# A change to a kernel

A Trainium2 kernel in Tile. Each change is traced through the code before it is run; then its result is given, and at the end why.

## The inputs

From the reference program:

~~~python
D_MODEL = 1024
BATCH = 1
SEQ = 256
DEPTH = 2
HEAD_DIM = 64
NA_HEADS = 8
NA_WIDTH = NA_HEADS * HEAD_DIM
GRID_W = 64
NA_KH_MAX = 8
NA_KW = 16
NA_QCOLS = 16
NA_KCOLS = NA_QCOLS + NA_KW
SW_HEADS = 8
SW_KV_HEADS = 2
SW_GROUP = SW_HEADS // SW_KV_HEADS
SW_WIDTH = SW_HEADS * HEAD_DIM
SW_KV_WIDTH = SW_KV_HEADS * HEAD_DIM
SW_WINDOW = 128
SW_BLOCK = 128
ROT_DIM = HEAD_DIM // 4
ROPE_THETA = 500000.0
OFF_QNA = NA_WIDTH
OFF_KNA = 2 * NA_WIDTH
OFF_VNA = 3 * NA_WIDTH
OFF_QSW = OFF_VNA + SW_WIDTH
OFF_KSW = OFF_QSW + SW_KV_WIDTH
OFF_VSW = OFF_KSW + SW_KV_WIDTH
N_BRANCHES = 2
PROJ_COLS = OFF_VSW + N_BRANCHES * D_MODEL
D_FF_DENSE = 2816
N_EXPERTS = 8
TOP_K = 2
D_FF_EXPERT = 3584
N_DENSE_LAYERS = (DEPTH + 1) // 2
N_MOE_LAYERS = DEPTH // 2
DEEPNORM_ALPHA = (2 * DEPTH) ** 0.25
DEEPNORM_BETA = (8 * DEPTH) ** -0.25
LN_EPS = 1e-5
NEG_INF = -1e30
kernel_name = "hybrid_natten_swa_moe_deepnorm"
~~~

The reference program's inputs, by name, type and shape:

~~~text
x: float32 [1, 256, 1024]
emb_ln_g: float32 [1024]
emb_ln_b: float32 [1024]
w_in: float32 [2, 1024, 4352]
b_gate: float32 [2, 2048]
na_rpb: float32 [2, 8, 15, 31]
sw_sink: float32 [2, 8]
w_branch_na: float32 [2, 512, 1024]
w_branch_sw: float32 [2, 512, 1024]
w_out: float32 [2, 1024, 1024]
ln1_g: float32 [2, 1024]
ln1_b: float32 [2, 1024]
ffn_w_gate: float32 [1, 1024, 2816]
ffn_w_up: float32 [1, 1024, 2816]
ffn_w_down: float32 [1, 2816, 1024]
moe_router: float32 [1, 1024, 8]
moe_w_gate: float32 [1, 8, 1024, 3584]
moe_w_up: float32 [1, 8, 1024, 3584]
moe_w_down: float32 [1, 8, 3584, 1024]
ln2_g: float32 [2, 1024]
ln2_b: float32 [2, 1024]
~~~

## The kernel

This version passes the check below.

~~~python
import math
from contextlib import ExitStack
import numpy as np
import concourse.bass as bass
import concourse.tile as tile
from concourse import mybir
from concourse.bass import ds
from concourse._compat import with_exitstack
F32 = mybir.dt.float32
F32R = mybir.dt.float32r
I32 = mybir.dt.int32
AF = mybir.ActivationFunctionType
OP = mybir.AluOpType
AX = mybir.AxisListType
S, D, DEPTH = 256, 1024, 2
KC = D // 128
HD = 64
NH = 8
GRID_W, NA_KW = 64, 16
PROJ = 4352
FD, FE, NE = 2816, 3584, 8
ALPHA = (2 * DEPTH) ** 0.25
EPS = 1e-5
NEG = -1e30
RPB_R, RPB_C = 15, 31
SLOTS = 128
C_COS, C_SIN, C_SWM, C_NAM, C_TRI, C_IOTA, C_ID, C_J, C_LOW, C_END = np.cumsum(
    [0, 16, 16, 512, 64, 128, 128, 128, 128, 64]).tolist()
def make_consts():
    c = np.zeros((128, C_END), np.float32)
    inv = np.float32(1.0) / (np.float32(500000.0) ** (np.arange(0, 16, 2, dtype=np.float32) / np.float32(16)))
    ang = np.arange(S, dtype=np.float32)[:, None] * inv[None, :].astype(np.float32)
    c[:, C_COS:C_SIN] = np.cos(ang).reshape(2, 128, 8).transpose(1, 0, 2).reshape(128, 16)
    c[:, C_SIN:C_SWM] = np.sin(ang).reshape(2, 128, 8).transpose(1, 0, 2).reshape(128, 16)
    q = np.arange(S)[:, None]
    k = np.arange(S)[None, :]
    m = np.where(np.abs(q - k) <= 128, 0.0, NEG).astype(np.float32)
    c[:, C_SWM:C_NAM] = m.reshape(2, 128, S).transpose(1, 0, 2).reshape(128, 512)
    qc = GRID_W - 1 - np.arange(128)[:, None] % GRID_W
    kc = np.arange(GRID_W)[None, :]
    st = np.clip(qc - NA_KW // 2, 0, GRID_W - NA_KW)
    c[:, C_NAM:C_TRI] = np.where((kc >= st) & (kc < st + NA_KW), 0.0, NEG)
    p = np.arange(128)
    c[:, C_TRI:C_IOTA] = (p[:, None] < p[None, :])
    c[:, C_IOTA:C_ID] = p[None, :] + 1
    c[:, C_ID:C_J] = np.eye(128)
    c[p, C_J + p + 63 - 2 * (p % 64)] = 1.0
    c[:, C_LOW:C_END] = (np.arange(8)[None, :] < np.arange(8)[:, None]).reshape(1, 64)
    return c
@with_exitstack
def tile_encoder(ctx: ExitStack, tc: tile.TileContext, x_in, emb_g, emb_b, w_in, b_gate, na_rpb, sw_sink,
                 w_bna, w_bsw, w_out, ln1_g, ln1_b, ffn_g, ffn_u, ffn_d, router, moe_g, moe_u, moe_d,
                 ln2_g, ln2_b, pcol_in, consts_in, out):
    nc = tc.nc
    pe, act, dve, pool = nc.tensor, nc.scalar, nc.vector, nc.gpsimd
    cp = ctx.enter_context(tc.tile_pool(name="consts", bufs=1))
    wp = ctx.enter_context(tc.tile_pool(name="weights", bufs=4))
    xp = ctx.enter_context(tc.tile_pool(name="xres", bufs=1))
    sp = ctx.enter_context(tc.tile_pool(name="small", bufs=4))
    pp = ctx.enter_context(tc.tile_pool(name="psum", bufs=4, space=bass.MemoryType.PSUM))
    def mm_bank():
        return pp.tile([128, 512], F32, tag="mm", name="mm")
    def acc_bank(i):
        return pp.tile([128, 512], F32, tag=f"a{i}", name=f"a{i}", bufs=1)
    flip = [0]
    def tr_bank():
        flip[0] ^= 1
        return acc_bank(2 + flip[0])
    def y_bank():
        flip[0] ^= 1
        return acc_bank(flip[0])
    xt = xp.tile([128, 2, D], F32, name="x")
    xsrc = x_in[0].rearrange("(t p) d -> p t d", p=128)
    nc.sync.dma_start(xt[:, 0], xsrc[:, 0])
    act.dma_start(xt[:, 1], xsrc[:, 1])
    cst = cp.tile([128, C_END], F32, name="cst")
    nc.sync.dma_start(cst, consts_in)
    pcol = cp.tile([128, 96], F32, name="pcol")
    act.dma_start(pcol, pcol_in)
    ident = cst[:, C_ID:C_J]
    rev = cst[:, C_J:C_LOW]
    tri = cst[:, C_TRI:C_IOTA]
    iota = cst[:, C_IOTA:C_ID]
    low = cst[:, C_LOW:C_END].rearrange("p (e f) -> p e f", e=NE)
    cos = cst[:, C_COS:C_SIN].rearrange("p (t f) -> p t f", t=2)
    sin = cst[:, C_SIN:C_SWM].rearrange("p (t f) -> p t f", t=2)
    swm = cst[:, C_SWM:C_NAM].rearrange("p (t k) -> p t k", t=2)
    nam = cst[:, C_NAM:C_TRI]
    sinks = cp.tile([128, DEPTH, NH], F32, name="sinks")
    pool.dma_start(sinks, sw_sink.rearrange("l h -> (l h)").partition_broadcast(128))
    revr = cp.tile([128, 128], F32R, name="revr")
    dve.tensor_copy(revr, rev)
    eps = cp.tile([128, 1], F32, name="eps")
    dve.memset(eps, EPS)
    hold = []
    def hold_back(n, a, v):
        hold[:] = [n, a.ins, v.ins]
    def load_w(src, a, b):
        raw = wp.tile([128, 2048], F32, tag="raw", name="raw")[:, :a * b].rearrange("p (a b) -> p a b", a=a)
        nc.sync.dma_start(raw, src)
        hi = wp.tile([128, 2048], F32R, tag="hi", name="hi")[:, :a * b].rearrange("p (a b) -> p a b", a=a)
        lo = wp.tile([128, 2048], F32R, tag="lo", name="lo")[:, :a * b].rearrange("p (a b) -> p a b", a=a)
        behind, after = hold and hold[0] <= 0, hold[1:]
        if hold:
            hold[0] -= 1
            if hold[0] < -8:
                hold.clear()
        with ExitStack() as es:
            if behind:
                es.enter_context(tc.issue_after(after[0]))
            act.activation(hi, raw, AF.Copy)
        with ExitStack() as es:
            if behind:
                es.enter_context(tc.issue_after(after[1]))
            dve.tensor_sub(lo, raw, hi)
        return hi, lo
    def mm3(o, lh, ll, rh, rl, first, last):
        pe.matmul(o, lh, rh, start=first, stop=False)
        pe.matmul(o, lh, rl, start=False, stop=False)
        pe.matmul(o, ll, rh, start=False, stop=last)
    def ln_stats(v):
        st = sp.tile([128, 2, 6], F32, name="bnst")
        mv = sp.tile([128, 2], F32, name="bnmv")
        rs = sp.tile([128, 1], F32, name="bnrs")
        for i in range(2):
            dve.bn_stats(st[:, i], v[:, i * 512:(i + 1) * 512])
        dve.bn_aggr(mv, st)
        act.activation(rs, mv[:, 1:2], AF.Sqrt, bias=eps)
        dve.reciprocal(rs, rs)
        return mv[:, 0:1], rs
    def ln_norm(v):
        mean, rs = ln_stats(v)
        dve.tensor_scalar(v, v, mean, rs, op0=OP.subtract, op1=OP.mult)
    def bcast(v):
        g = xp.tile([128, D], F32, tag="gb", name="gb", bufs=1)
        pool.dma_start(g, v.partition_broadcast(128))
        return g
    def ln_apply(x, gsrc, bsrc, eng):
        g = bcast(gsrc)
        for t in range(2):
            eng.tensor_mul(x[:, t], x[:, t], g)
        b = bcast(bsrc)
        for t in range(2):
            eng.tensor_add(x[:, t], x[:, t], b)
    def ln_col(ln, c):
        return pcol[:, ln * 16 + c:ln * 16 + c + 1], pcol[:, ln * 16 + 8 + c:ln * 16 + 9 + c]
    def to_xT(x, ln, full=None):
        if full is None:
            hi = xp.tile([128, KC, S], F32R, tag="xTh", name="xTh")
            lo = xp.tile([128, KC, S], F32R, tag="xTl", name="xTl")
        for c2 in range(KC // 2):
            ps = mm_bank().rearrange("p (c s) -> p c s", c=2)
            for t in range(2):
                for i in range(2):
                    c = 2 * c2 + i
                    pe.transpose(ps[:, i, t * 128:(t + 1) * 128], x[:, t, c * 128:(c + 1) * 128], ident)
            if full is not None:
                f = full[:, 2 * c2:2 * c2 + 2]
            else:
                f = sp.tile([128, 2, S], F32, tag="xTf", name="xTf", bufs=2)
            for i in range(2):
                c = 2 * c2 + i
                g, b = ln_col(ln, c)
                if full is not None and i:
                    dve.tensor_scalar(f[:, i], ps[:, i], g, b, op0=OP.mult, op1=OP.add)
                else:
                    a = act.activation(f[:, i], ps[:, i], AF.Identity, bias=b, scale=g)
            if full is None:
                dve.tensor_copy(hi[:, 2 * c2:2 * c2 + 2], f)
                v = dve.tensor_sub(lo[:, 2 * c2:2 * c2 + 2], f, hi[:, 2 * c2:2 * c2 + 2])
        if full is None:
            hold_back(2, a, v)
            return hi, lo
    def residual(x, accs):
        for t in range(2):
            for n in range(2):
                sl = x[:, t, n * 512:(n + 1) * 512]
                dve.scalar_tensor_tensor(sl, sl, ALPHA, accs[2 * t + n], op0=OP.mult, op1=OP.add)
            ln_norm(x[:, t])
    def mixer(l, xh, xl, x, mp):
        win = w_in[l].rearrange("(c p) n -> p c n", p=128)
        def proj_x(c0, n, evict):
            pss = [mm_bank() for _ in range(2)]
            for kh in range(2):
                wh, wl = load_w(win[:, kh * 4:kh * 4 + 4, c0:c0 + n], 4, n)
                for t in range(2):
                    for k in range(4):
                        c = kh * 4 + k
                        tk = slice(t * 128, (t + 1) * 128)
                        mm3(pss[t][:, :n], xh[:, c, tk], xl[:, c, tk], wh[:, k], wl[:, k], c == 0, c == 7)
            for t in range(2):
                evict(t, pss[t][:, :n])
        def proj_w(c0, evict):
            wh, wl = load_w(win[:, :, c0:c0 + 256], 8, 256)
            ps = mm_bank().rearrange("p (m s) -> p m s", m=2)
            for m in range(2):
                for c in range(KC):
                    cs = slice(m * 128, (m + 1) * 128)
                    mm3(ps[:, m], wh[:, c, cs], wl[:, c, cs], xh[:, c], xl[:, c], c == 0, c == 7)
            evict(ps)
        qksw = mp.tile([128, 2, 10, HD], F32, tag="qksw", name="qksw")
        vsw = mp.tile([128, 2, 2, HD], F32, name="vsw")
        vna = mp.tile([128, 2, NH, HD], F32, name="vna")
        qkT = mp.tile([128, 2, 4, S], F32, tag="qkT", name="qkT")
        qsT = mp.tile([128, 4, S], F32, name="qsT")
        ksT = mp.tile([128, 2, S], F32, name="ksT")
        gl = mp.tile([128, 16, S], F32, name="gl")
        def ev_kv(t, ps):
            act.activation(qksw[:, t, 8:10].rearrange("p h d -> p (h d)"), ps[:, :128], AF.Copy)
            act.activation(vsw[:, t].rearrange("p h d -> p (h d)"), ps[:, 128:256], AF.Copy)
        def ev_q(t, ps):
            act.activation(qksw[:, t, 0:8].rearrange("p h d -> p (h d)"), ps, AF.Copy, scale=0.125)
        proj_x(2048, 256, ev_kv)
        proj_x(1536, 512, ev_q)
        x1, x2 = qksw[:, :, :, 0:8], qksw[:, :, :, 8:16]
        cb = cos[:, :, None, :].to_broadcast([128, 2, 10, 8])
        sb = sin[:, :, None, :].to_broadcast([128, 2, 10, 8])
        rope = mp.tile([128, 3, 2, 10, 8], F32, tag="pt", name="rope", bufs=2)
        ra, rb, rc = (rope[:, i] for i in range(3))
        dve.tensor_mul(ra, x1, cb)
        dve.tensor_mul(rb, x2, sb)
        dve.tensor_mul(rc, x1, sb)
        dve.tensor_sub(x1, ra, rb)
        dve.tensor_mul(ra, x2, cb)
        dve.tensor_add(x2, ra, rc)
        kdup = mp.tile([128, 2, 2, 2, HD], F32, tag="pt", name="kdup", bufs=2)
        for i in range(2):
            dve.tensor_copy(kdup[:, :, :, i], qksw[:, :, 8:10])
        for c2 in range(3):
            ps = tr_bank().rearrange("p (c s) -> p c s", c=2)
            for i in range(2):
                for t in range(2):
                    ts = slice(t * 128, (t + 1) * 128)
                    src = qksw[:, t, 4 * c2 + 2 * i:4 * c2 + 2 * i + 2] if c2 < 2 else kdup[:, t, i]
                    pe.transpose(ps[:, i, ts], src.rearrange("p h d -> p (h d)"), ident)
            act.activation(qsT[:, 2 * c2:2 * c2 + 2] if c2 < 2 else ksT, ps, AF.Copy)
        def attend(c, qT, kT, v, sc, add, sink):
            nm = sp.tile([128, 4], F32, name="nm")
            src = []
            if add is None:
                nbh = mp.tile([128, 2, 2, S], F32R, tag="qksw", name="nbh")
            for i in range(2):
                pr = slice(i * 64, (i + 1) * 64)
                ps = mm_bank().rearrange("p (t s) -> p t s", t=2)
                if add is None:
                    nbl = sp.tile([128, 2, S], F32R, tag="xTf", name="nbl", bufs=2)
                    act.activation(nbh[:, i], sc[:, i], AF.Copy)
                    dve.tensor_sub(nbl, sc[:, i], nbh[:, i])
                    pe.matmul(ps, revr, nbh[:, i], start=True, stop=False)
                    pe.matmul(ps, revr, nbl, start=False, stop=False)
                for qt in range(2):
                    pe.matmul(ps[:, qt], qT[pr, qt * 128:(qt + 1) * 128], kT[pr], start=add is not None,
                              stop=add is not None or qt == 1)
                if add is None:
                    dve.reduce_max(nm[:, 2 * i:2 * i + 2], ps, axis=AX.X)
                    src += [ps[:, 0], ps[:, 1]]
                else:
                    dve.tensor_add(sc[:, i], ps, add)
            sc4 = sc.rearrange("p i t s -> p (i t) s")
            den = sp.tile([128, 4], F32, name="den")
            rec = sp.tile([128, 4], F32, name="rec")
            if add is not None:
                src = [sc4[:, j] for j in range(4)]
                dve.reduce_max(nm, sc4, axis=AX.X)
            if sink is not None:
                sk = sink.to_broadcast([128, 2, 2])
                dve.tensor_tensor(nm.rearrange("p (i t) -> p i t", i=2), nm.rearrange("p (i t) -> p i t", i=2), sk,
                                  op=OP.max)
            dve.tensor_scalar(nm, nm, -1.0, None, op0=OP.mult)
            for j in range(4):
                act.activation(sc4[:, j], src[j], AF.Exp, bias=nm[:, j:j + 1], accum_out=den[:, j:j + 1])
            if sink is not None:
                es = sp.tile([128, 4], F32, name="es")
                dve.tensor_tensor(es.rearrange("p (i t) -> p i t", i=2), nm.rearrange("p (i t) -> p i t", i=2), sk,
                                  op=OP.add)
                act.activation(es, es, AF.Exp)
                dve.tensor_add(den, den, es)
            dve.reciprocal(rec, den)
            dve.tensor_mul(sc4, sc4, rec[:, :, None].to_broadcast([128, 4, S]))
            yb = y_bank()[:, :S]
            pts = []
            for i in range(2):
                ps = tr_bank().rearrange("p (k s) -> p k s", k=2)
                for kc in range(2):
                    for qt in range(2):
                        pe.transpose(ps[:, kc, qt * 128:(qt + 1) * 128], sc[:, i, qt, kc * 128:(kc + 1) * 128], ident)
                pt = mp.tile([128, 2, S], F32, tag="pt", name="pt", bufs=2)
                act.activation(pt, ps, AF.Copy)
                pts.append(pt)
            for kc in range(2):
                for i in range(2):
                    pe.matmul(yb[i * 64:(i + 1) * 64], v(kc, i), pts[i][:, kc], start=kc == 0, stop=kc == 1)
            return yb
        def split_y(yb, yh, yl):
            act.activation(yh, yb, AF.Copy)
            dve.tensor_sub(yl, yb, yh)
        swh = mp.tile([128, 4, S], F32R, name="swh")
        swl = mp.tile([128, 4, S], F32R, name="swl")
        nah = mp.tile([128, 4, S], F32R, name="nah")
        nal = mp.tile([128, 4, S], F32R, name="nal")
        def sw_pair(c):
            sc = mp.tile([128, 2, 2, S], F32, tag="sc", name="sc", bufs=3)
            yb = attend(c, qsT[:, c], ksT[:, c // 2], lambda kc, i: vsw[:, kc, c // 2], sc, swm,
                        sinks[:, l, 2 * c:2 * c + 2, None])
            split_y(yb, swh[:, c], swl[:, c])
        def na_bias(c):
            sc = mp.tile([128, 2, 2, S], F32, tag="sc", name="nb", bufs=3)
            for qt in range(2):
                for r in range(2):
                    for i in range(2):
                        off = ((l * NH + 2 * c + i) * RPB_R + 7 - 2 * qt - r) * RPB_C + 15 - 63
                        src = bass.AP(tensor=na_rpb.tensor, offset=na_rpb.offset + off,
                                      ap=[[1, 64], [RPB_C, 4], [1, 64]])
                        pool.dma_start(sc[r * 64:(r + 1) * 64, i, qt].rearrange("p (k c) -> p k c", k=4), src)
            v = sc.rearrange("p i t (k c) -> p (i t k) c", k=4)
            pool.tensor_add(v, v, nam[:, None, :].to_broadcast([128, 16, 64]))
            return sc
        def na_pair(c, sc):
            yb = attend(c, qkT[:, 0, c], qkT[:, 1, c], lambda kc, i: vna[:, kc, 2 * c + i], sc, None, None)
            split_y(yb, nah[:, c], nal[:, c])
        nbs = {0: na_bias(0), 1: na_bias(1)}
        def ev_vna(t, ps):
            act.activation(vna[:, t].rearrange("p h d -> p (h d)"), ps, AF.Copy)
        sw_pair(0)
        proj_x(1024, 512, ev_vna)
        for c in range(4):
            if c:
                sw_pair(c)
            proj_w(c * 256, lambda ps, c=c: act.activation(
                qkT[:, c // 2, 2 * (c % 2):2 * (c % 2) + 2], ps, AF.Copy, scale=0.125 if c < 2 else 1.0))
        for j in range(8):
            if j % 2 == 0:
                c = j // 2
                na_pair(c, nbs.pop(c))
                if c < 2:
                    nbs[c + 2] = na_bias(c + 2)
            def ev_gate(ps, j=j):
                for m in range(2):
                    act.activation(gl[:, 2 * j + m], ps[:, m], AF.Identity,
                                   bias=pcol[:, 64 + l * 16 + 2 * j + m:65 + l * 16 + 2 * j + m])
            proj_w(2304 + j * 256, ev_gate)
        for i in range(2):
            sl = gl[:, 8 * i:8 * i + 8]
            act.activation(sl, sl, AF.Sigmoid)
        gl2 = gl.rearrange("p (b m) s -> p b m s", b=2)
        mh = xp.tile([128, KC, S], F32R, tag="xTh", name="mh")
        ml = xp.tile([128, KC, S], F32R, tag="xTl", name="ml")
        for n in range(2):
            ws = [load_w(wb[l].rearrange("(c p) n -> p c n", p=128)[:, :, n * 512:(n + 1) * 512], 4, 512)
                  for wb in (w_bna, w_bsw)]
            for mi in range(4):
                m = n * 4 + mi
                cs = slice(mi * 128, (mi + 1) * 128)
                ps = mm_bank().rearrange("p (b s) -> p b s", b=2)
                for b, (yh, yl) in enumerate(((nah, nal), (swh, swl))):
                    wh, wl = ws[b]
                    for c in range(4):
                        mm3(ps[:, b], wh[:, c, cs], wl[:, c, cs], yh[:, c], yl[:, c], c == 0, c == 3)
                tm = mp.tile([128, 2, S], F32, tag="pt", name="tm", bufs=2)
                dve.tensor_mul(tm, ps, gl2[:, :, m])
                dve.tensor_add(tm[:, 0], tm[:, 0], tm[:, 1])
                act.activation(mh[:, m], tm[:, 0], AF.Copy)
                dve.tensor_sub(ml[:, m], tm[:, 0], mh[:, m])
        wo = w_out[l].rearrange("(c p) n -> p c n", p=128)
        wos = [[load_w(wo[:, kh * 4:kh * 4 + 4, n * 512:(n + 1) * 512], 4, 512) for kh in range(2)] for n in range(2)]
        accs = [acc_bank(i) for i in range(4)]
        for t in range(2):
            tk = slice(t * 128, (t + 1) * 128)
            for n in range(2):
                for c in range(KC):
                    wh, wl = wos[n][c // 4]
                    mm3(accs[2 * t + n], mh[:, c, tk], ml[:, c, tk], wh[:, c % 4], wl[:, c % 4], c == 0, c == 7)
        residual(x, accs)
    def dense_ffn(x, xh, xl, fp):
        wg = ffn_g[0].rearrange("(c p) n -> p c n", p=128)
        wu = ffn_u[0].rearrange("(c p) n -> p c n", p=128)
        wd = ffn_d[0].rearrange("(c p) n -> p c n", p=128)
        accs = [acc_bank(i) for i in range(4)]
        NJ = FD // 256
        for j in range(NJ):
            gh, gl = load_w(wg[:, :, j * 256:(j + 1) * 256], 8, 256)
            uh, ul = load_w(wu[:, :, j * 256:(j + 1) * 256], 8, 256)
            hh = fp.tile([128, 2, S], F32R, name="hh", bufs=3)
            hl = fp.tile([128, 2, S], F32R, name="hl", bufs=3)
            for m in range(2):
                cs = slice(m * 128, (m + 1) * 128)
                ps = mm_bank().rearrange("p (b s) -> p b s", b=2)
                for b, (wh, wl) in enumerate(((gh, gl), (uh, ul))):
                    for c in range(KC):
                        mm3(ps[:, b], wh[:, c, cs], wl[:, c, cs], xh[:, c], xl[:, c], c == 0, c == 7)
                h = fp.tile([128, S], F32, name="h", bufs=3)
                act.activation(h, ps[:, 0], AF.Silu)
                dve.tensor_mul(h, h, ps[:, 1])
                act.activation(hh[:, m], h, AF.Copy)
                dve.tensor_sub(hl[:, m], h, hh[:, m])
            dh, dl = load_w(wd[:, 2 * j:2 * j + 2], 2, 1024)
            for t in range(2):
                tk = slice(t * 128, (t + 1) * 128)
                for n in range(2):
                    ns = slice(n * 512, (n + 1) * 512)
                    for m in range(2):
                        mm3(accs[2 * t + n], hh[:, m, tk], hl[:, m, tk], dh[:, m, ns], dl[:, m, ns],
                            j == 0 and m == 0, j == NJ - 1 and m == 1)
        residual(x, accs)
    for t in range(2):
        ln_norm(xt[:, t])
    xh, xl = to_xT(xt, 0)
    ln_apply(xt, emb_g, emb_b, pool)
    with tc.tile_pool(name="mix0", bufs=1) as mp:
        mixer(0, xh, xl, xt, mp)
    xh, xl = to_xT(xt, 1)
    ln_apply(xt, ln1_g[0], ln1_b[0], pool)
    with tc.tile_pool(name="ffn0", bufs=1) as fp:
        dense_ffn(xt, xh, xl, fp)
    xh, xl = to_xT(xt, 2)
    ln_apply(xt, ln2_g[0], ln2_b[0], pool)
    with tc.tile_pool(name="mix1", bufs=1) as mp:
        mixer(1, xh, xl, xt, mp)
    ep = ctx.enter_context(tc.tile_pool(name="moe", bufs=1))
    wr = ep.tile([128, KC, 32], F32, name="wr")
    pool.memset(wr, 0.0)
    pool.dma_start(wr[:, :, 0:NE], router[0].rearrange("(c p) e -> p c e", p=128))
    ones = ep.tile([128, 128], F32, name="ones")
    pool.memset(ones, 1.0)
    xth = ep.tile([128, 2, D], F32R, name="xth")
    xtl = ep.tile([128, 2, D], F32R, name="xtl")
    for t in range(2):
        act.activation(xth[:, t], xt[:, t], AF.Copy)
        dve.tensor_sub(xtl[:, t], xt[:, t], xth[:, t])
    xfull = xp.tile([128, KC, S], F32, tag="xTh", name="xfull")
    to_xT(xt, 3, full=xfull)
    ps = mm_bank()
    for c in range(KC):
        r = slice(32 * (c % 4), 32 * (c % 4) + 32)
        pe.matmul(ps[r, :S], wr[:, c], xfull[:, c], start=c < 4, stop=c >= 4)
    lgT = ep.tile([128, S], F32, name="lgT")
    dve.tensor_copy(lgT, ps[:, :S])
    ps = tr_bank().rearrange("p (t g e) -> p t g e", t=4, g=4)
    for t in range(2):
        pe.transpose(ps[:, t].rearrange("p g e -> p (g e)"), lgT[:, t * 128:(t + 1) * 128], ident)
    lg = ep.tile([128, 2, NE], F32, name="lg")
    dve.tensor_reduce(lg, ps[:, 0:2, :, 0:NE].rearrange("p t g e -> p t e g"), axis=AX.X, op=OP.add)
    gt = ep.tile([128, 2, NE, NE], F32, name="gt")
    eq = ep.tile([128, 2, NE, NE], F32, name="eq")
    this = lg[:, :, :, None].to_broadcast([128, 2, NE, NE])
    other = lg[:, :, None, :].to_broadcast([128, 2, NE, NE])
    dve.tensor_tensor(eq, other, this, op=OP.is_equal)
    dve.tensor_tensor(gt, other, this, op=OP.is_gt)
    dve.tensor_tensor(eq, eq, low[:, None].to_broadcast([128, 2, NE, NE]), op=OP.mult)
    dve.tensor_add(gt, gt, eq)
    rank = ep.tile([128, 2, NE], F32, name="rank")
    dve.tensor_reduce(rank, gt, axis=AX.X, op=OP.add)
    A = ep.tile([128, 2, NE], F32, name="A")
    dve.tensor_scalar(A, rank, 1.5, None, op0=OP.is_lt)
    ps = mm_bank()
    pe.matmul(ps[:, 0:8], tri, A[:, 0], start=True, stop=True)
    pe.matmul(ps[:, 8:16], ones, A[:, 0], start=True, stop=False)
    pe.matmul(ps[:, 8:16], tri, A[:, 1], start=False, stop=True)
    pe.matmul(ps[:, 16:24], ones, A[:, 0], start=True, stop=False)
    pe.matmul(ps[:, 16:24], ones, A[:, 1], start=False, stop=True)
    pos = ep.tile([128, 2, NE], F32, name="pos")
    dve.scalar_tensor_tensor(pos, ps[:, :16].rearrange("p (t e) -> p t e", t=2), 1.0, A, op0=OP.add, op1=OP.mult)
    cnt_f = ep.tile([128, NE], F32, name="cnt_f")
    act.activation(cnt_f, ps[:, 16:24], AF.Copy)
    def route_weights():
        oh = [ep.tile([128, 2, NE], F32, name=f"oh{i}") for i in range(2)]
        v = [ep.tile([128, 2], F32, name=f"v{i}") for i in range(2)]
        tmp = ep.tile([128, 2, NE], F32, name="rt_tmp")
        for i in range(2):
            dve.tensor_scalar(oh[i], rank, float(i), None, op0=OP.is_equal)
            dve.tensor_mul(tmp, oh[i], lg)
            dve.reduce_sum(v[i], tmp, axis=AX.X)
        w1 = ep.tile([128, 2], F32, name="w1")
        e2 = v[1]
        dve.tensor_sub(e2, v[1], v[0])
        act.activation(e2, e2, AF.Exp)
        dve.tensor_scalar(w1, e2, 1.0, None, op0=OP.add)
        dve.reciprocal(w1, w1)
        dve.tensor_mul(e2, e2, w1)
        comb = ep.tile([128, 2, NE], F32, name="comb")
        dve.tensor_mul(comb, oh[0], w1[:, :, None].to_broadcast([128, 2, NE]))
        dve.tensor_mul(tmp, oh[1], e2[:, :, None].to_broadcast([128, 2, NE]))
        dve.tensor_add(comb, comb, tmp)
        cmax = ep.tile([128, 1], F32, name="cmax")
        dve.reduce_max(cmax, cnt_f, axis=AX.X)
        cmi = ep.tile([128, 1], I32, name="cmi")
        dve.tensor_copy(cmi, cmax)
        return comb, cmi
    def gather(S_sel, n):
        gh = xp.tile([128, KC, 256], F32R, tag="xTh", name="geh")[:, :, :n]
        gl = xp.tile([128, KC, 256], F32R, tag="xTl", name="gel")[:, :, :n]
        for c2 in range(KC // 2):
            cs = slice(2 * c2, 2 * c2 + 2)
            ps = mm_bank().rearrange("p (c s) -> p c s", c=2)[:, :, :n]
            f = sp.tile([128, 2, S], F32, tag="xTf", name="gef", bufs=2)[:, :, :n]
            for i in range(2):
                c = 2 * c2 + i
                for k, src in enumerate((xth, xtl)):
                    for t in range(2):
                        pe.matmul(ps[:, i], src[:, t, c * 128:(c + 1) * 128], S_sel[:, t], start=k + t == 0,
                                  stop=k + t == 2)
                g, b = ln_col(3, c)
                act.activation(f[:, i], ps[:, i], AF.Identity, bias=b, scale=g)
            dve.tensor_copy(gh[:, cs], f)
            dve.tensor_sub(gl[:, cs], f, gh[:, cs])
        return gh, gl
    def select(S_sel, sl, pcols, base):
        for t in range(2):
            if base:
                dve.tensor_scalar(S_sel[:, t, sl], iota, float(base), pcols(t), op0=OP.add, op1=OP.is_equal)
            else:
                dve.tensor_scalar(S_sel[:, t, sl], iota, pcols(t), None, op0=OP.is_equal)
    NJ = FE // 512
    def expert_start(S_sel):
        ST = ep.tile([128, S], F32R, name="ST", bufs=2)
        ps = tr_bank()
        for t in range(2):
            pe.transpose(ps[:, t * 128:(t + 1) * 128], S_sel[:, t].bitcast(F32), ident)
        dve.tensor_copy(ST, ps[:, :S])
        return ST
    def gate_up(wg, wu, gh, gl, j):
        pss = []
        for w in (wg, wu):
            ps = mm_bank()
            for kh in range(2):
                wh, wl = load_w(w[:, kh * 4:kh * 4 + 4, j * 512:(j + 1) * 512], 4, 512)
                for k in range(4):
                    c = kh * 4 + k
                    mm3(ps, gh[:, c], gl[:, c], wh[:, k], wl[:, k], c == 0, c == 7)
            pss.append(ps)
        h = ep.tile([128, 512], F32, name="eh", bufs=2)
        act.activation(h, pss[0], AF.Silu)
        dve.tensor_mul(h, h, pss[1])
        return h
    def h_split(h):
        ps = tr_bank()
        for m in range(4):
            pe.transpose(ps[:, m * 128:(m + 1) * 128], h[:, m * 128:(m + 1) * 128], ident)
        hh = ep.tile([128, 512], F32R, tag="ehh", name="ehh", bufs=3)
        hl = ep.tile([128, 512], F32R, tag="ehl", name="ehl", bufs=3)
        act.activation(hh, ps, AF.Copy)
        dve.tensor_sub(hl, ps, hh)
        return hh, hl
    def down(wd, hh, hl, yb, j):
        for dhf in range(2):
            dh, dl = load_w(wd[:, 4 * j + 2 * dhf:4 * j + 2 * dhf + 2], 2, 1024)
            for k in range(2):
                m = 2 * dhf + k
                ms = slice(m * 128, (m + 1) * 128)
                for n in range(2):
                    ns = slice(n * 512, (n + 1) * 512)
                    mm3(yb[n], hh[:, ms], hl[:, ms], dh[:, k, ns], dl[:, k, ns],
                        j == 0 and m == 0, j == NJ - 1 and m == 3)
    def expert_end(ST, yb, ccols):
        ys = []
        for n in range(2):
            yh = ep.tile([128, 512], F32R, tag="ehh", name="yeh", bufs=3)
            yl = ep.tile([128, 512], F32R, tag="ehl", name="yel", bufs=3)
            act.activation(yh, yb[n], AF.Copy)
            dve.tensor_sub(yl, yb[n], yh)
            ys.append((yh, yl))
        for t in range(2):
            tk = slice(t * 128, (t + 1) * 128)
            for n in range(2):
                ns = slice(n * 512, (n + 1) * 512)
                ps = mm_bank()
                pe.matmul(ps, ST[:, tk], ys[n][0], start=True, stop=False)
                pe.matmul(ps, ST[:, tk], ys[n][1], start=False, stop=True)
                dve.scalar_tensor_tensor(xt[:, t, ns], ps, ccols(t), xt[:, t, ns], op0=OP.mult, op1=OP.add)
    mgv = moe_g[0].rearrange("e (c p) n -> p e c n", p=128)
    muv = moe_u[0].rearrange("e (c p) n -> p e c n", p=128)
    mdv = moe_d[0].rearrange("e (c p) n -> p e c n", p=128)
    def pair_start(pi):
        Sp = ep.tile([128, 2, 256], F32R, name="Sp", bufs=2)
        for i in range(2):
            e = 2 * pi + i
            select(Sp, slice(i * 128, (i + 1) * 128), lambda t: pos[:, t, e:e + 1], 0)
        return Sp, gather(Sp, 256)
    pair = pair_start(0)
    comb, cmi = route_weights()
    ln_apply(xt, ln1_g[1], ln1_b[1], pool)
    for t in range(2):
        pool.tensor_scalar(xt[:, t], xt[:, t], ALPHA, None, op0=OP.mult)
    late = None
    for e in range(NE):
        Sp, (gh, gl) = pair
        hs = slice(e % 2 * 128, e % 2 * 128 + 128)
        for j in range(NJ):
            h = gate_up(mgv[:, e], muv[:, e], gh[:, :, hs], gl[:, :, hs], j)
            if j == NJ - 1 and e % 2 and e + 1 < NE:
                pair = pair_start(e // 2 + 1)
            if late:
                late()
            if j == 0:
                ST = expert_start(Sp[:, :, hs])
                yb = [acc_bank(n) for n in range(2)]
            def late(e=e, j=j, h=h, ST=ST, yb=yb):
                hh, hl = h_split(h)
                down(mdv[:, e], hh, hl, yb, j)
                if j == NJ - 1:
                    expert_end(ST, yb, lambda t: comb[:, t, e:e + 1])
    late()
    gf = xp.tile([128, D], F32, tag="gb", name="gf", bufs=1)
    bf = ep.tile([128, D], F32, name="bf")
    pool.dma_start(gf, ln2_g[1].partition_broadcast(128))
    pool.dma_start(bf, ln2_b[1].partition_broadcast(128))
    cnt = nc.values_load(cmi[0:1, 0:1], min_val=0, max_val=S)
    with tc.If(cnt > SLOTS):
        with tc.For_i(0, NE, 1) as e:
            pe_col = ep.tile([128, 2, 1], F32, name="pe_col")
            ce_col = ep.tile([128, 2, 1], F32, name="ce_col")
            dve.tensor_copy(pe_col, pos[:, :, ds(e, 1)])
            dve.tensor_copy(ce_col, comb[:, :, ds(e, 1)])
            Sp = ep.tile([128, 2, 256], F32R, name="Sp", bufs=2)
            select(Sp, slice(0, 128), lambda t: pe_col[:, t], SLOTS)
            gh, gl = gather(Sp[:, :, 0:128], 128)
            wg, wu, wd = (w[:, ds(e, 1)].rearrange("p e c n -> p (e c) n") for w in (mgv, muv, mdv))
            ST = expert_start(Sp[:, :, 0:128])
            yb = [acc_bank(n) for n in range(2)]
            for j in range(NJ):
                hh, hl = h_split(gate_up(wg, wu, gh, gl, j))
                down(wd, hh, hl, yb, j)
            expert_end(ST, yb, lambda t: ce_col[:, t])
    ov = out[0].rearrange("(t p) d -> p t d", p=128)
    for t in range(2):
        mean, rs = ln_stats(xt[:, t])
        for n in range(2):
            ns = slice(n * 512, (n + 1) * 512)
            v = xt[:, t, ns]
            dve.scalar_tensor_tensor(v, v, mean, gf[:, ns], op0=OP.subtract, op1=OP.mult)
            dve.scalar_tensor_tensor(v, v, rs, bf[:, ns], op0=OP.mult, op1=OP.add)
            nc.sync.dma_start(ov[:, t, ns], v)
_INS = ["x", "emb_ln_g", "emb_ln_b", "w_in", "b_gate", "na_rpb", "sw_sink", "w_branch_na", "w_branch_sw", "w_out",
        "ln1_g", "ln1_b", "ffn_w_gate", "ffn_w_up", "ffn_w_down", "moe_router", "moe_w_gate", "moe_w_up",
        "moe_w_down", "ln2_g", "ln2_b"]
_OUTS = [((1, S, D), "float32")]
def kernel(**inputs):
    import numpy as _np
    import concourse.bacc as _bacc
    import concourse.tile as _tile
    from concourse import mybir as _mybir
    from concourse.bass_utils import run_bass_kernel_spmd as _run
    nc = _bacc.Bacc("TRN2", target_bir_lowering=False, num_devices=1)
    arrays, args = {}, []
    cols = [inputs["emb_ln_g"], inputs["emb_ln_b"]]
    for w, l in (("ln1", 0), ("ln2", 0), ("ln1", 1)):
        cols += [inputs[w + "_g"][l], inputs[w + "_b"][l]]
    cols += [v for v in inputs["b_gate"]]
    laid = {"consts": make_consts(),
            "pcol": _np.ascontiguousarray(_np.concatenate([_np.asarray(v).reshape(-1, 128) for v in cols]).T)}
    for name in _INS + ["pcol", "consts"]:
        a = laid[name] if name in laid else _np.ascontiguousarray(inputs[name])
        arrays[f"in_{name}_dram"] = a
        args.append(nc.dram_tensor(f"in_{name}_dram", a.shape, _mybir.dt.from_np(a.dtype), kind="ExternalInput").ap())
    for i, (shape, dtype) in enumerate(_OUTS):
        dt = _mybir.dt.from_np(_np.dtype(dtype))
        args.append(nc.dram_tensor(f"out_{i}_dram", shape, dt, kind="ExternalOutput").ap())
    with _tile.TileContext(nc) as tc:
        tile_encoder(tc, *args)
    r = _run(nc, [arrays], core_ids=[0])
    return r.results[0]["out_0_dram"]
~~~

## The check

Each version is built for the chip and then run in the instruction-level simulator with its race detector on. The run must end, and the outputs must be finite and agree with the reference within bounds. A version can fail by a data race, a semaphore race, a deadlock, NaN or inf, wrong values, a read of memory that it has not written, or a refusal by the build. The simulator fills memory that was never written with NaN and refuses most reads of bytes that still belong to an earlier tile. Tile gives a tile its slot at its first write; tiles of one tag take their slots in the order in which the code first writes them, while other ready work may be reordered; a deadlock over slots is found when the kernel is built. The race detector takes semaphore waits and drains, with what follows from them, as order. Queue order serves between TensorE's matmuls and transposes, except in the row-tile case below; on another engine it does not order a compute instruction's write after an earlier compute instruction's read, whatever the distance. It also counts as data races, when nothing orders them, two engines on one PSUM bank and 32-partition quadrant, reads included; two matmuls from different row tiles of one tiling mode into one bank and quadrant; and two Pool instructions in which different Q7 cores both read or both write the same 16 partitions, the cores being counted from each operand's start partition. A wait on an engine's compute instruction covers its earlier compute instructions. Most reads of SBUF or PSUM bytes last written under another tensor's name are refused, padding included.

## Change 1, to the kernel above

~~~diff
--- before.py
+++ after.py
@@ -8,6 +8,7 @@
 from concourse._compat import with_exitstack
 F32 = mybir.dt.float32
 F32R = mybir.dt.float32r
+BF16 = mybir.dt.bfloat16
 I32 = mybir.dt.int32
 AF = mybir.ActivationFunctionType
 OP = mybir.AluOpType
@@ -95,8 +96,16 @@
     hold = []
     def hold_back(n, a, v):
         hold[:] = [n, a.ins, v.ins]
+    extra = []
+    turn = [0]
+    only_extra = [None]
+    def raw_tile(room=None):
+        turn[0] += 1
+        if room or (room is None and len(extra) > 1 and turn[0] % 8 < 4):
+            return extra[0].tile([128, 2048], F32, tag="xraw", name="xraw")
+        return wp.tile([128, 2048], F32, tag="raw", name="raw")
     def load_w(src, a, b):
-        raw = wp.tile([128, 2048], F32, tag="raw", name="raw")[:, :a * b].rearrange("p (a b) -> p a b", a=a)
+        raw = raw_tile(only_extra[0])[:, :a * b].rearrange("p (a b) -> p a b", a=a)
         nc.sync.dma_start(raw, src)
         hi = wp.tile([128, 2048], F32R, tag="hi", name="hi")[:, :a * b].rearrange("p (a b) -> p a b", a=a)
         lo = wp.tile([128, 2048], F32R, tag="lo", name="lo")[:, :a * b].rearrange("p (a b) -> p a b", a=a)
@@ -118,6 +127,7 @@
         pe.matmul(o, lh, rh, start=first, stop=False)
         pe.matmul(o, lh, rl, start=False, stop=False)
         pe.matmul(o, ll, rh, start=False, stop=last)
+    sq = []
     def ln_stats(v):
         st = sp.tile([128, 2, 6], F32, name="bnst")
         mv = sp.tile([128, 2], F32, name="bnmv")
@@ -125,12 +135,12 @@
         for i in range(2):
             dve.bn_stats(st[:, i], v[:, i * 512:(i + 1) * 512])
         dve.bn_aggr(mv, st)
-        act.activation(rs, mv[:, 1:2], AF.Sqrt, bias=eps)
+        sq[:] = [act.activation(rs, mv[:, 1:2], AF.Sqrt, bias=eps)]
         dve.reciprocal(rs, rs)
         return mv[:, 0:1], rs
     def ln_norm(v):
         mean, rs = ln_stats(v)
-        dve.tensor_scalar(v, v, mean, rs, op0=OP.subtract, op1=OP.mult)
+        return sq[0], dve.tensor_scalar(v, v, mean, rs, op0=OP.subtract, op1=OP.mult)
     def bcast(v):
         g = xp.tile([128, D], F32, tag="gb", name="gb", bufs=1)
         pool.dma_start(g, v.partition_broadcast(128))
@@ -176,8 +186,10 @@
             for n in range(2):
                 sl = x[:, t, n * 512:(n + 1) * 512]
                 dve.scalar_tensor_tensor(sl, sl, ALPHA, accs[2 * t + n], op0=OP.mult, op1=OP.add)
-            ln_norm(x[:, t])
-    def mixer(l, xh, xl, x, mp):
+            a, v = ln_norm(x[:, t])
+        hold_back(2, a, v)
+    def mixer(l, xh, xl, x, mp, close_attention):
+        ap = open_pool("att%d" % l, 1, "right")
         win = w_in[l].rearrange("(c p) n -> p c n", p=128)
         def proj_x(c0, n, evict):
             pss = [mm_bank() for _ in range(2)]
@@ -198,12 +210,12 @@
                     cs = slice(m * 128, (m + 1) * 128)
                     mm3(ps[:, m], wh[:, c, cs], wl[:, c, cs], xh[:, c], xl[:, c], c == 0, c == 7)
             evict(ps)
-        qksw = mp.tile([128, 2, 10, HD], F32, tag="qksw", name="qksw")
-        vsw = mp.tile([128, 2, 2, HD], F32, name="vsw")
-        vna = mp.tile([128, 2, NH, HD], F32, name="vna")
-        qkT = mp.tile([128, 2, 4, S], F32, tag="qkT", name="qkT")
-        qsT = mp.tile([128, 4, S], F32, name="qsT")
-        ksT = mp.tile([128, 2, S], F32, name="ksT")
+        qksw = ap.tile([128, 2, 10, HD], F32, tag="qksw", name="qksw")
+        vsw = ap.tile([128, 2, 2, HD], F32, name="vsw")
+        vna = ap.tile([128, 2, NH, HD], F32, name="vna")
+        qkT = ap.tile([128, 2, 4, S], F32, tag="qkT", name="qkT")
+        qsT = ap.tile([128, 4, S], F32, name="qsT")
+        ksT = ap.tile([128, 2, S], F32, name="ksT")
         gl = mp.tile([128, 16, S], F32, name="gl")
         def ev_kv(t, ps):
             act.activation(qksw[:, t, 8:10].rearrange("p h d -> p (h d)"), ps[:, :128], AF.Copy)
@@ -215,7 +227,7 @@
         x1, x2 = qksw[:, :, :, 0:8], qksw[:, :, :, 8:16]
         cb = cos[:, :, None, :].to_broadcast([128, 2, 10, 8])
         sb = sin[:, :, None, :].to_broadcast([128, 2, 10, 8])
-        rope = mp.tile([128, 3, 2, 10, 8], F32, tag="pt", name="rope", bufs=2)
+        rope = ap.tile([128, 3, 2, 10, 8], F32, tag="pt", name="rope", bufs=2)
         ra, rb, rc = (rope[:, i] for i in range(3))
         dve.tensor_mul(ra, x1, cb)
         dve.tensor_mul(rb, x2, sb)
@@ -223,7 +235,7 @@
         dve.tensor_sub(x1, ra, rb)
         dve.tensor_mul(ra, x2, cb)
         dve.tensor_add(x2, ra, rc)
-        kdup = mp.tile([128, 2, 2, 2, HD], F32, tag="pt", name="kdup", bufs=2)
+        kdup = ap.tile([128, 2, 2, 2, HD], F32, tag="pt", name="kdup", bufs=2)
         for i in range(2):
             dve.tensor_copy(kdup[:, :, :, i], qksw[:, :, 8:10])
         for c2 in range(3):
@@ -238,7 +250,7 @@
             nm = sp.tile([128, 4], F32, name="nm")
             src = []
             if add is None:
-                nbh = mp.tile([128, 2, 2, S], F32R, tag="qksw", name="nbh")
+                nbh = ap.tile([128, 2, 2, S], F32R, tag="qksw", name="nbh")
             for i in range(2):
                 pr = slice(i * 64, (i + 1) * 64)
                 ps = mm_bank().rearrange("p (t s) -> p t s", t=2)
@@ -284,7 +296,7 @@
                 for kc in range(2):
                     for qt in range(2):
                         pe.transpose(ps[:, kc, qt * 128:(qt + 1) * 128], sc[:, i, qt, kc * 128:(kc + 1) * 128], ident)
-                pt = mp.tile([128, 2, S], F32, tag="pt", name="pt", bufs=2)
+                pt = ap.tile([128, 2, S], F32, tag="pt", name="pt", bufs=2)
                 act.activation(pt, ps, AF.Copy)
                 pts.append(pt)
             for kc in range(2):
@@ -299,12 +311,12 @@
         nah = mp.tile([128, 4, S], F32R, name="nah")
         nal = mp.tile([128, 4, S], F32R, name="nal")
         def sw_pair(c):
-            sc = mp.tile([128, 2, 2, S], F32, tag="sc", name="sc", bufs=3)
+            sc = ap.tile([128, 2, 2, S], F32, tag="sc", name="sc", bufs=3)
             yb = attend(c, qsT[:, c], ksT[:, c // 2], lambda kc, i: vsw[:, kc, c // 2], sc, swm,
                         sinks[:, l, 2 * c:2 * c + 2, None])
             split_y(yb, swh[:, c], swl[:, c])
         def na_bias(c):
-            sc = mp.tile([128, 2, 2, S], F32, tag="sc", name="nb", bufs=3)
+            sc = ap.tile([128, 2, 2, S], F32, tag="sc", name="nb", bufs=3)
             for qt in range(2):
                 for r in range(2):
                     for i in range(2):
@@ -339,6 +351,7 @@
                     act.activation(gl[:, 2 * j + m], ps[:, m], AF.Identity,
                                    bias=pcol[:, 64 + l * 16 + 2 * j + m:65 + l * 16 + 2 * j + m])
             proj_w(2304 + j * 256, ev_gate)
+        close_attention(ap)
         for i in range(2):
             sl = gl[:, 8 * i:8 * i + 8]
             act.activation(sl, sl, AF.Sigmoid)
@@ -356,7 +369,7 @@
                     wh, wl = ws[b]
                     for c in range(4):
                         mm3(ps[:, b], wh[:, c, cs], wl[:, c, cs], yh[:, c], yl[:, c], c == 0, c == 3)
-                tm = mp.tile([128, 2, S], F32, tag="pt", name="tm", bufs=2)
+                tm = sp.tile([128, 2, S], F32, tag="xTf", name="tm", bufs=2)
                 dve.tensor_mul(tm, ps, gl2[:, :, m])
                 dve.tensor_add(tm[:, 0], tm[:, 0], tm[:, 1])
                 act.activation(mh[:, m], tm[:, 0], AF.Copy)
@@ -371,6 +384,12 @@
                     wh, wl = wos[n][c // 4]
                     mm3(accs[2 * t + n], mh[:, c, tk], ml[:, c, tk], wh[:, c % 4], wl[:, c % 4], c == 0, c == 7)
         residual(x, accs)
+    pools = {}
+    def open_pool(name, bufs, side):
+        es = ExitStack()
+        p = es.enter_context(tc.tile_pool(name=name, bufs=bufs, side=side, reuse_waits="tile"))
+        pools[name] = es
+        return p
     def dense_ffn(x, xh, xl, fp):
         wg = ffn_g[0].rearrange("(c p) n -> p c n", p=128)
         wu = ffn_u[0].rearrange("(c p) n -> p c n", p=128)
@@ -407,21 +426,27 @@
     xh, xl = to_xT(xt, 0)
     ln_apply(xt, emb_g, emb_b, pool)
     with tc.tile_pool(name="mix0", bufs=1) as mp:
-        mixer(0, xh, xl, xt, mp)
+        mixer(0, xh, xl, xt, mp, lambda ap: pools["att0"].close())
     xh, xl = to_xT(xt, 1)
     ln_apply(xt, ln1_g[0], ln1_b[0], pool)
     with tc.tile_pool(name="ffn0", bufs=1) as fp:
         dense_ffn(xt, xh, xl, fp)
     xh, xl = to_xT(xt, 2)
     ln_apply(xt, ln2_g[0], ln2_b[0], pool)
-    with tc.tile_pool(name="mix1", bufs=1) as mp:
-        mixer(1, xh, xl, xt, mp)
-    ep = ctx.enter_context(tc.tile_pool(name="moe", bufs=1))
+    def prefetch_room(ap):
+        pools["att1"].close()
+        extra.append(open_pool("wextra", 4, "right"))
+        ctx.push(pools["wextra"])
+    with tc.tile_pool(name="mix1", bufs=1, reuse_waits="tile") as mp:
+        mixer(1, xh, xl, xt, mp, prefetch_room)
+    ep = ctx.enter_context(tc.tile_pool(name="moe", bufs=1, reuse_waits="tile"))
     wr = ep.tile([128, KC, 32], F32, name="wr")
     pool.memset(wr, 0.0)
     pool.dma_start(wr[:, :, 0:NE], router[0].rearrange("(c p) e -> p c e", p=128))
-    ones = ep.tile([128, 128], F32, name="ones")
+    ones = ep.tile([128, 128], BF16, name="ones")
     pool.memset(ones, 1.0)
+    trib = ep.tile([128, 128], BF16, name="trib")
+    pool.tensor_copy(trib, tri)
     xth = ep.tile([128, 2, D], F32R, name="xth")
     xtl = ep.tile([128, 2, D], F32R, name="xtl")
     for t in range(2):
@@ -433,14 +458,14 @@
     for c in range(KC):
         r = slice(32 * (c % 4), 32 * (c % 4) + 32)
         pe.matmul(ps[r, :S], wr[:, c], xfull[:, c], start=c < 4, stop=c >= 4)
-    lgT = ep.tile([128, S], F32, name="lgT")
+    lgT = sp.tile([128, S], F32, tag="xTf", name="lgT", bufs=2)
     dve.tensor_copy(lgT, ps[:, :S])
     ps = tr_bank().rearrange("p (t g e) -> p t g e", t=4, g=4)
     for t in range(2):
         pe.transpose(ps[:, t].rearrange("p g e -> p (g e)"), lgT[:, t * 128:(t + 1) * 128], ident)
     lg = ep.tile([128, 2, NE], F32, name="lg")
     dve.tensor_reduce(lg, ps[:, 0:2, :, 0:NE].rearrange("p t g e -> p t e g"), axis=AX.X, op=OP.add)
-    gt = ep.tile([128, 2, NE, NE], F32, name="gt")
+    gt = sp.tile([128, 2, NE, NE], F32, tag="xTf", name="gt", bufs=2)
     eq = ep.tile([128, 2, NE, NE], F32, name="eq")
     this = lg[:, :, :, None].to_broadcast([128, 2, NE, NE])
     other = lg[:, :, None, :].to_broadcast([128, 2, NE, NE])
@@ -450,14 +475,16 @@
     dve.tensor_add(gt, gt, eq)
     rank = ep.tile([128, 2, NE], F32, name="rank")
     dve.tensor_reduce(rank, gt, axis=AX.X, op=OP.add)
+    Ab = ep.tile([128, 2, NE], BF16, name="Ab")
+    dve.tensor_scalar(Ab, rank, 1.5, None, op0=OP.is_lt)
     A = ep.tile([128, 2, NE], F32, name="A")
     dve.tensor_scalar(A, rank, 1.5, None, op0=OP.is_lt)
     ps = mm_bank()
-    pe.matmul(ps[:, 0:8], tri, A[:, 0], start=True, stop=True)
-    pe.matmul(ps[:, 8:16], ones, A[:, 0], start=True, stop=False)
-    pe.matmul(ps[:, 8:16], tri, A[:, 1], start=False, stop=True)
-    pe.matmul(ps[:, 16:24], ones, A[:, 0], start=True, stop=False)
-    pe.matmul(ps[:, 16:24], ones, A[:, 1], start=False, stop=True)
+    pe.matmul(ps[:, 0:8], trib, Ab[:, 0], start=True, stop=True)
+    pe.matmul(ps[:, 8:16], ones, Ab[:, 0], start=True, stop=False)
+    pe.matmul(ps[:, 8:16], trib, Ab[:, 1], start=False, stop=True)
+    pe.matmul(ps[:, 16:24], ones, Ab[:, 0], start=True, stop=False)
+    pe.matmul(ps[:, 16:24], ones, Ab[:, 1], start=False, stop=True)
     pos = ep.tile([128, 2, NE], F32, name="pos")
     dve.scalar_tensor_tensor(pos, ps[:, :16].rearrange("p (t e) -> p t e", t=2), 1.0, A, op0=OP.add, op1=OP.mult)
     cnt_f = ep.tile([128, NE], F32, name="cnt_f")
@@ -576,6 +603,8 @@
             e = 2 * pi + i
             select(Sp, slice(i * 128, (i + 1) * 128), lambda t: pos[:, t, e:e + 1], 0)
         return Sp, gather(Sp, 256)
+    extra.append(True)
+    turn[0] = -1
     pair = pair_start(0)
     comb, cmi = route_weights()
     ln_apply(xt, ln1_g[1], ln1_b[1], pool)
@@ -600,12 +629,12 @@
                 if j == NJ - 1:
                     expert_end(ST, yb, lambda t: comb[:, t, e:e + 1])
     late()
-    gf = xp.tile([128, D], F32, tag="gb", name="gf", bufs=1)
-    bf = ep.tile([128, D], F32, name="bf")
-    pool.dma_start(gf, ln2_g[1].partition_broadcast(128))
+    gf = bcast(ln2_g[1])
+    bf = raw_tile(False)[:, :D]
     pool.dma_start(bf, ln2_b[1].partition_broadcast(128))
     cnt = nc.values_load(cmi[0:1, 0:1], min_val=0, max_val=S)
     with tc.If(cnt > SLOTS):
+        only_extra[0] = True
         with tc.For_i(0, NE, 1) as e:
             pe_col = ep.tile([128, 2, 1], F32, name="pe_col")
             ce_col = ep.tile([128, 2, 1], F32, name="ce_col")
~~~

### Trace

1. Hunks in order.
 - `BF16` is added.
 - `raw_tile` picks tag `xraw` (pool `extra[0]`) or tag `raw` (pool `wp`); `load_w` calls it with `only_extra[0]`.
 - `ln_stats` stores the Sqrt in `sq`; `ln_norm` returns two instructions; `residual` calls `hold_back(2, a, v)`.
 - `mixer` puts qksw, vsw, vna, qkT, qsT, ksT, pt and sc into a right-side pool `ap`, which `close_attention` closes after the gate loop; `tm` moves to `sp` tag `xTf`.
 - `open_pool` and `prefetch_room` appear; `mix1` and `moe` take `reuse_waits="tile"`.
 - `ones` turns bf16; `trib` and `Ab` are new; the five position matmuls use them.
 - `lgT` and `gt` move to `xTf`.
 - `extra.append(True)` and `turn[0] = -1` come before `pair_start(0)`.
 - `gf` comes from `bcast`, `bf` from `raw_tile(False)`; `only_extra[0] = True` inside the If.

2. raw_tile by hand. Until `prefetch_room`, `extra` is empty, so `len(extra) > 1` is false and tag `raw` is used. After it the length is 1, so the w_branch and w_out loads still use `raw`. After `extra.append(True)` the length is 2, and `turn` goes from -1 to 0 on the first load. Turns 0 to 3 (both halves of wg, then of wu, j=0) go to `xraw`; 4 to 7 go to `raw`; the last of 8·42 = 336 loads is turn 335, and 335 % 8 = 7 gives `raw`. `extra[0]` is always the pool, never the `True`.

3. Can alternating tags deadlock? Each raw tile is freed by its own Copy and `tensor_sub`, which need `hi`/`lo` slots; those are freed by matmuls earlier in the code. Every wait therefore points to earlier code, also when four `xraw` transfers run ahead. Nothing in the alternation makes an earlier tile wait on a later one.

4. hold_back from `residual`. In mixer 0 and dense_ffn, `to_xT` follows with no load between and overwrites `hold`. After mixer 1, `to_xT(xt, 3, full=xfull)` does not touch it, so the state is [2, a, v] at the first expert load. Loads 1 and 2 see 2 and 1; from load 3 to load 11 the casts get an edge behind the last residual Sqrt (ScalarE) and the last `tensor_scalar` (VectorE), and then `hold` is cleared. Both were traced before the loads and neither needs a later load. The edges are on matching engines, `after[0]` for ScalarE and `after[1]` for VectorE. No cycle follows.

5. Lifetime of `ap`. Does anything use an attention tile after `close_attention(ap)`? Behind it come gl, mh, ml, nah, nal, swh, swl, tm and accs, besides the weight tiles, the `mm` banks and what `residual` uses, none of which is in `ap`. gl and the four y tiles are in `mp`, mh/ml in `xp`, tm in `sp`. The last attention use is `na_pair(3, ...)` at j=6. Python names: `pools` and `open_pool` are bound before the first `mixer` call. Closed.

6. `tm`, `lgT`, `gt` on `xTf`, two slots of 2048 B. tm is 2·256·4 = 2048 B, lgT 1024, gt 512, gef 2048. First-write order: nbl, eight tm, lgT, gt, four gef. lgT is released by its transposes, gt by `dve.tensor_reduce(rank, gt, ...)`, both before the gathers in code. Each tile writes all the bytes it later reads: lgT's 256 columns come from `ps[:, :S]`, and gt is fully written by is_gt. No stale read.

7. PSUM content for `lgT`: eight matmuls write all four 32-partition quadrants, 256 columns; that code is unchanged.

8. bf16 operands. `trib` is a Pool cast of 0/1 values from SBUF, `Ab` a VectorE compare giving 0/1, `ones` a memset of 1. All are exact in bf16; both operands of each matmul are bf16, and the Trainium skill's PSUM page says accumulation goes into fp32 words, so counts to 256 are exact. Groups: columns 0:8 finish; 8:16 start, then accumulate; 16:24 start only after 8:16 is complete. A start clears the bank's bits but not its data, so earlier sums survive. `pos` uses the fp32 `A`. The Pool instructions all start at partition 0, so each core keeps its own 16 partitions. No accumulating VectorE op writes bf16.

9. Space, in bytes per partition, padded to 32.
 - consts: 4736+384+64+512+32 = 5728. wp: 12·8192 = 98304. xp: 8192+4096+8192+8192 = 28672. sp: bnst 256, bnmv 128, bnrs 128, nm/den/rec/es 512, xTf 4096 = 5120. Fixed sum 137824.
 - Limit, from the SBUF page: 224−16 = about 208 KiB, about 212,800, leaving about 75,000.
 - mix: gl 16384 + four 4096 = 32768. att: 5120+1024+4096+8192+4096+2048+4096+12288 = 40960. Sum 73728, fits.
 - mix1 with wextra (4·8192 = 32768): 65536, fits.
 - moe may take about 75,000−32768, about 42,200. wr 1024, ones+trib 512, xth+xtl 16384, lg 64, eq 512, rank 64, Ab 32, A 64, pos 64, cnt_f 32, oh 128, v 64, rt_tmp 64, w1 32, comb 64, cmax+cmi 64 come to 19168; ST 2048, eh 4096, ehh+ehl 12288, Sp 4096, pe_col+ce_col 64 bring 41760. That leaves about 500 B. It fits, narrowly; the removal of bf, gt and lgT from `ep` is what makes room.

10. att1 spanned about 171,900 to about 212,800; wextra takes about 180,100 up; moe runs from 137824 to 179584, over mix1 (to 170592) and over the low part of att1. So expert tiles and `xraw` lie on bytes of closed pools. `reuse_waits="tile"` on these pools asks for waits per tile; the builder's code for it is not printed. Tile generates all semaphores from its access history, so nothing in the printed lines leaves such a pair unordered. The close order also holds: wextra is on the other side from mix1, and `ctx.push` makes it close after `ep`.

11. `bf` on tag `raw`. It is written before the If by `pool.dma_start(bf, ...)` and read at the end. Could a load in the loop want its slot? `only_extra[0] = True` makes each of the 42 loads per iteration take `xraw`, so tag `raw` sees no further tile. 42 is not a multiple of 4, but the default back edge is a full barrier. The write covers all 1024 columns later read. `gf` uses tag `gb`, whose last user is the `ln1_b[1]` add on Pool; nothing in the If uses that tag.

12. Weighing. No step found a certain fault. The residual doubts are the about 500 B of spare room (a build refusal if the builder keeps more for itself) and the reuse of closed pools' bytes across sides (a race if waits were missed). The riskiest new access is the early `xraw` DMA into att1's former bytes; the line that closes it is `tc.tile_pool(name=name, bufs=bufs, side=side, reuse_waits="tile")`. The forecast is that the version passes.

Verdict before the run: it passes the check (chance of passing: 82 in 100).

### Result

The version passed the check.

## Why change 1 passed

A near version deadlocked:

~~~text
DeadlockException: Deadlock detected!
Tile xraw_13023 (needed by I-12937, BassTileConditionalBlock from kernel.py::631) is waiting for a slot of tag 'xraw' (without tag= or offset=, a tile's tag is its name) of pool 'wextra' (bufs=4); only 1 of that tag's slots is held (by xraw_12920), but this control-flow block can't start until as many are free as its body uses.
If the tiles on a line above must be live at the same time, raise bufs= for their tag or give some of them another tag.
  line 681, in kernel: with _tile.TileContext(nc) as tc:
~~~

From that version to this one (the hunks that bear on the fault; 2 others are left out):

~~~diff
--- before.py
+++ after.py
@@ -99,11 +99,12 @@
     extra = []
     turn = [0]
-    def raw_tile():
+    only_extra = [None]
+    def raw_tile(room=None):
         turn[0] += 1
-        if extra and turn[0] % 8 < 4:
+        if room or (room is None and len(extra) > 1 and turn[0] % 8 < 4):
             return extra[0].tile([128, 2048], F32, tag="xraw", name="xraw")
         return wp.tile([128, 2048], F32, tag="raw", name="raw")
     def load_w(src, a, b):
-        raw = raw_tile()[:, :a * b].rearrange("p (a b) -> p a b", a=a)
+        raw = raw_tile(only_extra[0])[:, :a * b].rearrange("p (a b) -> p a b", a=a)
         nc.sync.dma_start(raw, src)
         hi = wp.tile([128, 2048], F32R, tag="hi", name="hi")[:, :a * b].rearrange("p (a b) -> p a b", a=a)
@@ -141,13 +142,13 @@
         mean, rs = ln_stats(v)
         return sq[0], dve.tensor_scalar(v, v, mean, rs, op0=OP.subtract, op1=OP.mult)
-    def bcast(gsrc, bsrc):
-        gb = raw_tile().rearrange("p (a b) -> p a b", a=2)
-        pool.dma_start(gb[:, 0], gsrc.partition_broadcast(128))
-        pool.dma_start(gb[:, 1], bsrc.partition_broadcast(128))
-        return gb[:, 0], gb[:, 1]
+    def bcast(v):
+        g = xp.tile([128, D], F32, tag="gb", name="gb", bufs=1)
+        pool.dma_start(g, v.partition_broadcast(128))
+        return g
     def ln_apply(x, gsrc, bsrc, eng):
-        g, b = bcast(gsrc, bsrc)
+        g = bcast(gsrc)
         for t in range(2):
             eng.tensor_mul(x[:, t], x[:, t], g)
+        b = bcast(bsrc)
         for t in range(2):
             eng.tensor_add(x[:, t], x[:, t], b)
@@ -603,4 +604,6 @@
             select(Sp, slice(i * 128, (i + 1) * 128), lambda t: pos[:, t, e:e + 1], 0)
         return Sp, gather(Sp, 256)
+    extra.append(True)
+    turn[0] = -1
     pair = pair_start(0)
     comb, cmi = route_weights()
@@ -627,7 +630,10 @@
                     expert_end(ST, yb, lambda t: comb[:, t, e:e + 1])
     late()
-    gf, bf = bcast(ln2_g[1], ln2_b[1])
+    gf = bcast(ln2_g[1])
+    bf = raw_tile(False)[:, :D]
+    pool.dma_start(bf, ln2_b[1].partition_broadcast(128))
     cnt = nc.values_load(cmi[0:1, 0:1], min_val=0, max_val=S)
     with tc.If(cnt > SLOTS):
+        only_extra[0] = True
         with tc.For_i(0, NE, 1) as e:
             pe_col = ep.tile([128, 2, 1], F32, name="pe_col")
~~~

The easiest place to break is the slot budget of `tc.If(cnt > SLOTS)`. The message states the rule: a control-flow block cannot start until as many slots of a tag are free as its body uses.

The near version drew its last affine tile with `gf, bf = bcast(ln2_g[1], ln2_b[1])`, through a parameterless `raw_tile()`. By count, that version's calls before the If are 26 loads per mixer, 33 in `dense_ffn`, 336 in the experts, and five `bcast` calls. The last is therefore call 426, and 426 % 8 = 2 selects `xraw`. That tile is read after the If, so it keeps one of the four slots while the body's loads use `xraw`. It is likely the `xraw_12920` of the message: nothing could free it before the block, and the block could not start.

Here no `xraw` tile lives across the If. `gf` takes tag `gb`, and `bf = raw_tile(False)[:, :D]` takes tag `raw`. Inside, `only_extra[0] = True` sends all 42 loads of an iteration to `xraw`, so the body asks for neither held tag. The `xraw` tiles of the expert loads are freed by their own Copy and `tensor_sub`.

On a chip. No chip run of this version is shown, and a pass in the simulator leaves that open.

The trace in hindsight. Step 11 decided it: it asked whether a load in the loop could want the slot of `bf`, and closed that with `only_extra[0] = True`. It did not state the builder's rule that the block needs its slots free at the start. Recounted: 336 loads, 41760 B for `moe` and about 500 B to spare all hold. Step 12 named the early `xraw` transfer as the riskiest access; the near run's failure came at the If instead. Step 10 rested on unprinted builder code for `reuse_waits="tile"`. The pass settles the space doubt and, for the simulator and the code that this run executed, the reuse of closed pools' bytes.

To carry over. When a change lets loads inside a Tile `If` draw from a new slot tag, list the tiles of that tag written before the block and read after it: if the body itself uses none of them, the block, as the message puts it, can't start until as many of that tag's slots are free as its body uses.
